# Two-layer trunk: sparse paged attention followed by a state-space layer

A Trainium2 kernel in Tile, and a series of changes to it. Each change is traced through the code, then its result is given.

Each linear layer streams weight blocks by SP DMA, splits weights and activations into high and low F32R parts, and accumulates three matmuls per block in PSUM; `weave` interleaves its steps with a side generator. Starting beside the `wo` projection, `ssm_matrices` steps through `m_first` and `m_second` for 16 values of `m` and leaves three sets of matrices in DRAM: `dmi`, `dca` and `dT`. `m_first` multiplies powers of the transition into `mt` and `cat_`, and `m_second` transposes `mt`, multiplies `b8` by `cat_` into `kall`, and stores the results. Later `evac_u` forms chunk states, `scan` carries them from chunk to chunk, and `y_first` adds the `tm` and `cm` terms that `y_second` turns into `dy`. Tracked accesses to the tiles order the engines and the DMAs, and a pool slot is reused only after every access to its earlier tile has ended.

## The inputs

The reference program's inputs, by name, type and shape:

~~~text
x_prompt: float32 [1, 512, 2048]
x_sample: float32 [8, 4, 2048]
cache_k: float32 [1, 160, 128, 4, 128]
cache_v: float32 [1, 160, 128, 4, 128]
cache_kidx: float32 [1, 160, 128, 64]
state_ssm_re: float32 [1, 8, 128, 64]
state_ssm_im: float32 [1, 8, 128, 64]
page_table: int32 [8, 16]
p_prompt: float32 [2, 1, 512, 256]
p_sample: float32 [2, 8, 4, 256]
norm_w: float32 [2, 2048]
final_norm_w: float32 [2048]
rel_bias: float32 [32, 16]
attn_w_in: float32 [1, 2048, 6224]
attn_w_out: float32 [1, 2048, 2048]
ssm_w_in: float32 [1, 2048, 4096]
ssm_lambda_re: float32 [1, 128, 64]
ssm_lambda_im: float32 [1, 128, 64]
ssm_log_dt: float32 [1, 128]
ssm_b_re: float32 [1, 128, 64, 16]
ssm_b_im: float32 [1, 128, 64, 16]
ssm_c_re: float32 [1, 128, 16, 64]
ssm_c_im: float32 [1, 128, 16, 64]
ssm_d: float32 [1, 2048]
ssm_w_glu: float32 [1, 2048, 2048]
ssm_b_glu: float32 [1, 2048]
ssm_w_out: float32 [1, 2048, 2048]
ple_norm_w: float32 [2, 2048]
ple_w_gate: float32 [2, 2048, 2048]
ple_w_proj: float32 [2, 256, 2048]
~~~

## The kernel

This version passes the check below. Parts that the changes do not touch are left out, as marked.

~~~python
import math
from contextlib import ExitStack, nullcontext
import numpy as np
import concourse.bass as bass
import concourse.tile as tile
from concourse import mybir
from concourse.bass import IndirectOffsetOnAxis, ds
from concourse._compat import with_exitstack
F32 = mybir.dt.float32
F32R = mybir.dt.float32r
BF16 = mybir.dt.bfloat16
I32 = mybir.dt.int32
AF = mybir.ActivationFunctionType
ALU = mybir.AluOpType
AX = mybir.AxisListType
PSUM = bass.MemoryType.PSUM
P = 128
D = 2048
KB = 16
SEQ = 512
NB = 8
TS = 4
T = 544
HT = 272
PAST = 2048
NPOOL = 160
NPG = 16
TOPK_P = 128
TOPK_S = 256
EPS = 1e-6
BIG = 1e30
INADM = -3.0e38
FILL = -3.2e38
MARK = -3.4e38
QSC = 128 ** -0.5
LS = PAST + 32
W = 192
def _lay_cols(a):
    k, n = a.shape
    return np.ascontiguousarray(a.reshape(k // P, P, n // P, P).transpose(2, 1, 0, 3))
def _perm1():
    order = []
    for kr in range(8):
        k = 7 - kr
        if k < 4:
            order += [SEQ + 4 * b + k for b in range(NB)]
        order += [8 * c + k for c in range(64)]
    return np.array(order)
# ... lines 49 to 142 left out
OUT_SHAPES = [(KB, P, T), (4, P, T), (4, P, T), (64, T), (2, P, 64), (2, P, 64, NB)]
# ... lines 144 to 158 left out
def trunk(ctx: ExitStack, tc: tile.TileContext, a: dict, outs: list, upto: int = 99, dbg: dict = None):
# ... lines 160 to 163 left out
    def opn(st, name, bufs=1, side="left"):
        return st.enter_context(tc.tile_pool(name=name, bufs=bufs, side=side, reuse_waits="tile"))
# ... lines 166 to 169 left out
    def open_psum(st, lin, one):
        psum[:] = [st.enter_context(tc.tile_pool(name=f"{n}{lin}", bufs=b, space=PSUM, reuse_waits="tile"))
                   for n, b in (("plin", lin), ("pps", one))]
    def bank(name):
        return psum[1].tile([P, 512], F32, name=name, tag="ps")
    def lin2(name):
        return psum[0].tile([P, 2, 512], F32, name=name, tag="lin")
    ps0 = ctx.enter_context(ExitStack())
    open_psum(ps0, 3, 2)
    def mm(out, lhsT, rhs, start, stop):
        pe.matmul(out, lhsT=lhsT, rhs=rhs, start=start, stop=stop)
    ca = const.tile([P, CA_N], F32, name="ca")
    ident = ca[:, CA_ID:CA_ID + P]
    nw = const.tile([P, KB, 6], F32, name="nw")
    act.dma_start(nw, a["nw"])
    rstd = const.tile([P, T], F32, name="rstd")
    nrm = const.tile([P, 3, 5], F32, name="nrm")
    pool.memset(nrm, 1.0)
    act.activation(nrm[:, 0], nrm[:, 1], AF.Square)
    def halves(t):
        return t.rearrange("p (c n) -> p c n", c=2)
    rstd2 = halves(rstd)
    def new_x(pl=None):
        return ((pl or xpool[0]).tile([P, T], F32R, name="xh", tag="xh"),
                (pl or xpool[0]).tile([P, T], F32R, name="xl", tag="xl"))
    last_x = [None]
    def split(x, src, wcol=None):
        xh, xl = x
        if wcol is None:
            act.activation(xh, src, AF.Copy)
            dve.tensor_tensor(xl, src, xh.bitcast(F32), op=ALU.subtract)
        else:
            last_x[0] = act.activation(xh, src, AF.Copy, scale=wcol).ins
            dve.scalar_tensor_tensor(xl, src, wcol, xh.bitcast(F32), op0=ALU.mult, op1=ALU.subtract)
        return x
    def make_x(src, wcol=None, pl=None):
        return split(new_x(pl), src, wcol)
    last_w = [None]
    def load_w(src, shape):
        n = shape[0] * shape[1]
        raw = wp.tile([P, 1024], F32, name="wraw", tag="wraw", bufs=2)
        hi = wp.tile([P, 1024], F32R, name="whi", tag="whi")
        lo = wp.tile([P, 1024], F32R, name="wlo", tag="wlo")
        last_w[0] = sp.dma_start(raw[:, :n].rearrange("p (k m) -> p k m", k=shape[0]), src).ins
        act.activation(hi[:, :n], raw[:, :n], AF.Copy)
        dve.tensor_tensor(lo[:, :n], raw[:, :n], hi[:, :n].bitcast(F32), op=ALU.subtract)
        return (hi[:, :n].rearrange("p (k m) -> p k m", k=shape[0]),
                lo[:, :n].rearrange("p (k m) -> p k m", k=shape[0]))
    def mm3(outs2, wh, wl, x, first, last):
        xh, xl = x
        for n, (w_, x_) in enumerate(((wh, xh), (wh, xl), (wl, xh))):
            for c in range(2):
                mm(outs2[c], w_, x_[:, c * HT:(c + 1) * HT], first and n == 0, last and n == 2)
    def linear(wsrc, X, nblk, evac, M=P, first=None, split_last=False):
        for m in range(nblk):
            ps = lin2("lin")
# ... lines 226 to 244 left out
    def wblk(w):
        return lambda m, hf: w[m][:, hf * 8:(hf + 1) * 8, :]
    def weave(main, side, rate, drain=True):
        due = 0.0
        for i, _ in enumerate(main):
            due += rate(i) / 4 if callable(rate) else rate / 4
            while due >= 1.0:
                next(side, None)
                due -= 1.0
        if drain:
            for _ in side:
                pass
    def run(gen):
        for _ in gen:
            pass
    def chain(*gens):
        for g in gens:
            yield from g
    def tmp(name):
        return tpool[0].tile([P, T], F32, name=name, tag="t")
    class Norm:
        def __init__(self, *accs):
            self.accs = accs
            self.seen = set()
        def add(self, src, which=0, cc=slice(0, T), warm=False):
            acc, eng = self.accs[which], (dve, pool)[which]
            if which not in self.seen:
                self.seen.add(which)
                act.activation(acc, src, AF.Square)
            else:
                sq = tmp("sq")
                act.activation(sq[:, cc], src[:, cc], AF.Square)
                if warm:
                    act.activation(nrm[:, 1, :1], sq[:, cc.start:cc.start + 1], AF.Sqrt)
                eng.tensor_tensor(acc[:, cc], acc[:, cc], sq[:, cc], op=ALU.add)
# ... lines 280 to 310 left out
    def unit(name):
        return up.tile([P, T], F32, name=name, tag="u")
# ... lines 313 to 318 left out
    qpad = ac.tile([P, NB, 4, 32], F32, name="qpad")
# ... lines 320 to 328 left out
    n0 = Norm(*[n0p.tile([P, T], F32, name=f"nacc{i}") for i in range(2)])
# ... lines 330 to 346 left out
    negid = ac.tile([P, P], BF16, name="negid")
    dve.tensor_scalar(negid, ident, BIG, None, op0=ALU.mult)
    nsel = [ac.tile([P, 128 * (tt + 1)], BF16, name=f"nsel{tt}") for tt in range(4)]
    expd = ac.tile([P, 4, P], BF16, name="expd")
    zb = ac.tile([P, P], BF16, name="zb")
    pool.memset(zb, 0.0)
    nsel_s = ac.tile([P, 544], BF16, name="nsel_s")
    pti = ac.tile([P, NB * NPG], I32, name="pti")
    sp.dma_start(pti, bass.AP(tensor=a["pt"].tensor, offset=a["pt"].offset, ap=[[0, P], [1, NB * NPG]]))
    idk = ac.tile([P, NB * NPG], I32, name="idk")
    dve.tensor_scalar(idk, pti, 128.0, ca[:, CA_ROW:CA_ROW + 1], op0=ALU.mult, op1=ALU.add)
    idi = ac.tile([P, 4, NPG], I32, name="idi")
# ... lines 359 to 363 left out
    HS = P * 384
    kw = tmp("kw")
    kz = [ac2.tile([P, T], F32, name=f"kz{i}") for i in range(2)]
    cb = ac2.tile([P, CB_OH], F32, name="cb")
# ... lines 368 to 370 left out
    zt = ac2.tile([P, 8], F32, name="zt")
    pool.memset(zt, 0.0)
    def tables():
# ... lines 374 to 379 left out
        rb = ac2.tile([32, 16], F32, name="rb")
# ... lines 381 to 388 left out
    def evac_ki(m, ps):
        dve.tensor_tensor(halves(kw[:80]), ps, rstd2[:80], op=ALU.mult)
        act.copy(kz[0][0:64], kw[0:64])
        pool.dma_start(kz[1][64:128], kw[0:64])
        pool.dma_start(o_ki, kw[0:64])
    run(linear(wki, X, 1, evac_ki, M=80, first=first))
    qi = [upq.tile([P, T], F32, name=f"qi{m}", tag="qi") for m in range(8)]
    def evac_qi(m, ps):
        dve.tensor_tensor(halves(qi[m]), ps, rstd2, op=ALU.mult)
# ... lines 398 to 401 left out
    def pt_(name=None):
        cnt[0] += 1
        return pq.tile([P, W], F32, name=f"pq{cnt[0]}" if name is None else name)
    def tt(o, x, y, op):
        ops.append(lambda: dve.tensor_tensor(o, x, y, op=op))
        return o
    def tsc(o, x, s1, s2, op0, op1=None):
        if op1 is None:
            ops.append(lambda: dve.tensor_scalar(o, x, s1, None, op0=op0))
        else:
            ops.append(lambda: dve.tensor_scalar(o, x, s1, s2, op0=op0, op1=op1))
        return o
    MAGIC = 12582912.0
    M_, A_, S_ = ALU.mult, ALU.add, ALU.subtract
    ni = pq.tile([P, W], I32, name="ni")
    def horner(o, x, cs):
        tsc(o, x, cs[0], cs[1], M_, A_)
        for c in cs[2:]:
            tt(o, o, x, M_)
            tsc(o, o, c, None, A_)
        return o
    tn, tr, tq = pt_(), pt_(), pt_()
    def expf(o, x):
        tsc(o, x, -87.0, 88.0, ALU.max, ALU.min)
        tsc(tn, o, 1.0 / math.log(2.0), MAGIC, M_, A_)
        tsc(tn, tn, MAGIC, None, S_)
        tsc(tr, tn, -0.693359375, None, M_)
        tt(tr, tr, o, A_)
        tsc(tq, tn, 2.12194440e-4, None, M_)
        tt(tr, tr, tq, A_)
        horner(o, tr, [1.0 / math.factorial(n) for n in range(8, -1, -1)])
        tsc(tn, tn, 127.0, 8388608.0, A_, M_)
        ops.append(lambda: dve.tensor_copy(ni, tn))
        return tt(o, o, ni.bitcast(F32), M_)
    lam = pq.tile([P, 3, W], F32, name="lam")
# ... lines 437 to 443 left out
    tt(ang, lim, dt_, M_)
    tsc(tn, ang, 1.0 / (2 * math.pi), MAGIC, M_, A_)
    tsc(tn, tn, MAGIC, None, S_)
    for cw in (6.28125, 1.9350051879882812e-3, 3.019916050561733e-7):
        tsc(tq, tn, -cw, None, M_)
        tt(ang, ang, tq, A_)
    tsc(ang, ang, 0.25, None, M_)
    sn, cs, x2 = pt_(), pt_(), pt_()
# ... lines 452 to 456 left out
    for _ in range(2):
        tt(tq, sn, sn, M_)
        tt(sn, sn, cs, M_)
        tsc(sn, sn, 2.0, None, M_)
        tsc(cs, tq, -2.0, 1.0, M_, A_)
    rec = pq.tile([P, 16, 240], F32, name="rec")
    v12 = lambda x: x.rearrange("p (m w) -> p m w", m=16)
# ... lines 464 to 474 left out
    tt(tq, lim, lim, M_)
    tt(den, den, tq, A_)
    ops.append(lambda: dve.reciprocal(den, den))
    tsc(am1, ar, -1.0, None, A_)
    cov = lambda r: rec[:, :, 216 + 12 * r:228 + 12 * r]
    tt(co[0], am1, lre, M_)
    tt(tq, ai, lim, M_)
    tt(co[0], co[0], tq, A_)
    tt(cov(0), v12(co[0]), v12(den), M_)
    tt(co[1], ai, lre, M_)
# ... lines 485 to 488 left out
    dpa = tc.dram_tile([2, P, 3, 64], F32, name="dpa")
    sg, nsg = ca[:, CA_SG:CA_SG + 1], ca[:, CA_NSG:CA_NSG + 1]
    def powers():
        t3, a3, b3 = v12(tq), v12(ar), v12(ai)
        for n in range(2, 9):
# ... lines 494 to 499 left out
            dve.tensor_tensor(t3, pi_, a3, op=M_)
            dve.tensor_tensor(wi, wi, t3, op=A_)
            if n in (4, 8):
                e3 = pq.tile([P, 3, 16, 4], F32, name=f"e3_{n}")
# ... lines 504 to 508 left out
        r9 = lambda r: rec[:, :, 108 * r:108 * r + 108].rearrange("p m (n w) -> p m n w", w=12)[:, :, :, 4:]
        dve.tensor_scalar(cov(1)[:, :, 4:], cov(1)[:, :, 4:], sg, None, op0=M_)
        dve.tensor_scalar(r9(0), r9(0), nsg, None, op0=M_)
        dve.tensor_scalar(r9(1), r9(1), -1.0, None, op0=M_)
        pool.dma_start(drec.rearrange("m p c -> p m c"), rec)
    def zero_fill(kr):
        off = kr * 10240 + (72 if kr >= 4 else 0)
        sp.dma_start(bass.AP(tensor=dus.tensor, offset=dus.offset + off, ap=[[80, P], [P * 640, KB], [1, 8]]),
                     zt[:, None].to_broadcast([P, KB, 8]))
        if kr == 7:
            return
        n = (7 - kr) * 16
        sp.dma_start(bass.AP(tensor=dT.tensor, offset=dT.offset + kr * 2048, ap=[[P, 16], [P * P, P], [1, n]]),
                     kz[0][64:80, None, :n].to_broadcast([16, P, n]))
    def param_ops():
        for op in ops:
            op()
            yield
        yield from powers()
    params = param_ops()
    weave(linear(wblk(a["wqi"]), X, 8, evac_qi, first=qi_first), params, 19)
    prm.close()
    ps0.close()
    open_psum(ctx, 2, 4)
    ip = opn(st0, "ip")
    ip2 = opn(st0, "ip2", 2)
    def prompt_scores():
        wtok, sc = [], []
        for tt in range(1, 4):
            wps = bank("wps")
            pe.transpose(wps[:, :80], kw[:80, tt * P:(tt + 1) * P], ident[:80, :80])
            w_ = ip.tile([P, 16], F32, name=f"wtok{tt}")
            act.activation(w_, wps[:, 64:80], AF.Copy, scale=1.0 / 32)
            wtok.append(w_)
        def scores(tt):
            S = P * (tt + 1)
            s = ip2.tile([P, 512], F32, name="sc")[:, :S]
            sc.append(s)
            for h in range(16):
                qps = bank("qps")
                mm(qps[:, :S], qi[h // 2][:, tt * P:(tt + 1) * P], kz[h % 2][:, :S], True, True)
                rl = ip2.tile([P, 512], F32, name="rl")
                act.activation(rl[:, :S], qps[:, :S], AF.Relu)
                wcol = wtok[tt - 1][:, h:h + 1]
                if h == 0:
                    dve.tensor_scalar(s[:, :S - P], rl[:, :S - P], wcol, None, op0=ALU.mult)
                    dve.scalar_tensor_tensor(s[:, S - P:], rl[:, S - P:S], wcol, cb[:, CB_M0:CB_M0 + P],
                                             op0=ALU.mult, op1=ALU.add)
                else:
                    dve.scalar_tensor_tensor(s, rl[:, :S], wcol, s, op0=ALU.mult, op1=ALU.add)
                if h % 2:
                    yield
        def select(tt):
            s = sc[tt - 1]
            for r in range(TOPK_P // 8):
                m8 = ip2.tile([P, 8], F32, name="m8")
                dve.max(m8, s)
                dve.match_replace(s, m8, s, MARK)
                if r % 2:
                    yield
            dve.tensor_scalar(nsel[tt], s, MARK, None, op0=ALU.is_gt)
        yield from chain(scores(1), scores(2), select(1), scores(3), select(2), select(3))
    def sample_scores():
        qbd = ip.tile([P, 4, P], F32, name="qbd")
        pool.memset(qbd, 0.0)
        qis = ip2.tile([P, 512], F32, name="rl")[:, :256].rearrange("p (m c) -> p m c", m=8)
        for m in range(8):
            pool.tensor_copy(qis[:, m, :], qi[m][:, SEQ:T])
        for h2 in range(2):
            sps = bank("sps")
            mm(sps[:, :256], cb[:, CB_S0 + h2 * P:CB_S0 + (h2 + 1) * P], qis.rearrange("p m c -> p (m c)"), True, True)
            sv = sps[:, :256].rearrange("p (m r e t) -> p r e m t", m=8, r=4, e=2)
            for b2 in range(2):
                rows = slice(64 * b2, 64 * b2 + 64)
                for pr in range(4):
                    act.copy(qbd[rows, pr, 64 * b2:64 * b2 + 64].rearrange("p (m e t) -> p e m t", m=8, e=2)[:, h2],
                             sv[rows, pr, b2])
        yield
        wps = bank("wps")
        mm(wps[:, :32], cb[:80, CB_REP:CB_REP + P], kw[:80, SEQ:T], True, True)
        wbf = ip.tile([P, 160], F32, name="wbd")
        pool.memset(wbf, 0.0)
        dve.scalar_tensor_tensor(wbf.rearrange("p (a b) -> p a b", a=4)[:, :, :8],
                                 wps[:, :32].rearrange("p (a b) -> p a b", a=4), 1.0 / 32,
                                 cb[:, None, CB_WM:CB_WM + 8].to_broadcast([P, 4, 8]), op0=ALU.mult, op1=ALU.mult)
        kn = ip.tile([P, 32], F32, name="kn")
        pool.tensor_tensor(kn, kz[0][:, SEQ:T], kz[1][:, SEQ:T], op=ALU.add)
        ssc = ip.tile([P, 544], F32, name="ssc")
        pool.memset(ssc[:, 512:], FILL)
        yield
        acc = bank("sacc")
        for pr in range(4):
            rl = []
            for c in range(4):
                kt = ip2.tile([P, 544], F32, name="kit", bufs=5)[:, :512]
# ... lines 604 to 617 left out
        rl = ip2.tile([P, 512], F32, name="rl")[:, :P]
# ... lines 619 to 623 left out
        wk = ip.tile([P, 544], F32, name="wk")
        lst = ip.tile([P, 256], F32, name="lst")
# ... lines 626 to 634 left out
        two = lambda tag: [ip2.tile([P, 512], F32, name=tag)[:32].rearrange("p (l k) -> p l k", l=2) for _ in range(2)]
# ... lines 636 to 647 left out
        tr = ip.tile([32, 2], F32, name="tr")
# ... lines 649 to 652 left out
        trb = ip.tile([P, 2], F32, name="trb")
# ... lines 654 to 656 left out
        eq, cum = wk, ip2.tile([P, 544], F32, name="kit", bufs=5)
# ... lines 658 to 682 left out
    def evac_q(h, ps):
        q.append(unit(f"q{h}"))
        dve.scalar_tensor_tensor(halves(q[h]), ps, -QSC, rstd2, op0=ALU.mult, op1=ALU.mult)
        g, r = h // 4, h % 4
        src = q[h][:, SEQ:T].rearrange("p (b e t) -> p e b t", e=2, t=4)
        dst = qpad.rearrange("p (b e) g (f t r) -> p e f g r b t", e=2, f=2, t=4)
        for e in range(2):
            pool.tensor_copy(dst[:, e, e, g, r], src[:, e])
# ... lines 691 to 708 left out
    vtok = sgo.tile([P, 4, 512], F32, name="vtok")
    vnew = sgo.tile([32, 512], F32, name="vnew")
    kT = [sgo.tile([P, T], F32, name=f"kT{g}") for g in range(4)]
    sgs = sgo.tile([P, KB, 32], F32, name="sgs")
    osamp = sgo.tile([P, KB, 32], F32, name="osamp")
    bS = sgo.tile([P, 256], F32, name="bS")
    bN = sgo.tile([P, 32], F32, name="bN")
# ... lines 716 to 720 left out
    def evac_k(m, ps):
        dve.tensor_tensor(halves(kT[m]), ps, rstd2, op=ALU.mult)
        sp.dma_start(o_k[m], kT[m])
    def evac_v(m, ps):
        v = tmp("v")
        dve.tensor_tensor(halves(v), ps, rstd2, op=ALU.mult)
        sp.dma_start(o_v[m], v)
        tp = bank("vtp")
        for tt in range(4):
            pe.transpose(tp[:, tt * P:(tt + 1) * P], v[:, tt * P:(tt + 1) * P], ident)
        act.copy(vtok[:, :, m * P:(m + 1) * P], tp.rearrange("p (a b) -> p a b", a=4))
        tp = bank("vtp")
        pe.transpose(tp[:32, :P], v[:, SEQ:T], ident)
        act.copy(vnew[:, m * P:(m + 1) * P], tp[:32, :P])
    def evac_gate(m, ps):
        g = tmp("g")
        dve.scalar_tensor_tensor(halves(g), ps, 0.5, rstd2, op0=ALU.mult, op1=ALU.mult)
        th = tmp("th")
        act.activation(th, g, AF.Tanh)
        dve.scalar_tensor_tensor(g, th, 1.0, g, op0=ALU.add, op1=ALU.mult)
        sp.dma_start(dsg[m], g)
        pool.tensor_copy(sgs[:, m, :], g[:, SEQ:T])
    paged = []
    def load_page(src, b, j, dst):
        col = b * NPG + j
        if j % 2 == 0:
            pool.indirect_dma_start(dst, None, src, IndirectOffsetOnAxis(ap=idk[:, col:col + 1], axis=0))
            return
        cm = tc.issue_after(paged[-8].ins) if len(paged) >= 8 else nullcontext()
        with cm:
            pg = sp.value_load(pti[0:1, col:col + 1], min_val=0, max_val=NPOOL - 1)
        paged.append(sp.dma_start(dst, src.rearrange("(n p) e -> n p e", p=P)[ds(pg, 1)].rearrange("o p e -> (o p) e")))
    def load_chunk(src, pr, c, name):
        tiles = []
        for b2 in range(2):
            t = kv(name)
            for j in range(2):
                load_page(src, 2 * pr + b2, 2 * c + j, t[:, j, :])
            tiles.append(t)
        return tiles
    def kv(name):
        return ap_.tile([P, 2, 512], F32, name=name, tag="kv", bufs=4)
    def pair(pr):
        L = ap_.tile([P, LS], F32, name="L", bufs=1)
        mx = ap_.tile([P, 8], F32, name="mx")
# ... lines 766 to 798 left out
        for c in range(10):
            if c < 9:
                n = 2 if c < 8 else 1
                tp = bank("stp")
                pt_ = ap_.tile([P, 2, P], F32, name="pt")
# ... lines 804 to 827 left out
        for b2 in range(2):
            ot = ap_.tile([P, 2, P], F32, name="pt")[:, 0]
# ... lines 830 to 842 left out
    bias = [hp.tile([P, 512], F32, name=f"bias{i}", bufs=1) for i in range(3)]
    for b in bias:
        pool.memset(b[:, :256], 0.0)
    def parts(src, name):
        hi, lo = (hp.tile([P, src.shape[-1]], F32R, name=f"{name}{i}") for i in range(2))
        act.activation(hi, src, AF.Copy)
        pool.tensor_tensor(lo, src, hi.bitcast(F32), op=ALU.subtract)
        return hi, lo
    kparts = [None]
    def head(h):
# ... lines 853 to 859 left out
        sg = hp.tile([P, SEQ], F32, name="sg")
        sp.dma_start(sg, dsg[h][:, :SEQ])
        pT = hp.tile([P, 4, 512], F32, name="pT")
        st = hp.tile([P, 3, 4], F32, name="st")
        prs = []
        for tt in range(4):
            S = P * (tt + 1)
# ... lines 867 to 875 left out
            pr_ = hp.tile([P, 512], F32, name="pr", bufs=8)
# ... lines 877 to 884 left out
        for tt in range(4):
            S = P * (tt + 1)
            tp = bank("tp")
            for s in range(tt + 1):
                pe.transpose(tp[:, s * P:(s + 1) * P], prs[tt][:, s * P:(s + 1) * P], ident)
            act.copy(pT[:, :tt + 1, tt * P:(tt + 1) * P], tp[:, :S].rearrange("p (a b) -> p a b", b=P))
            yield
        op = bank("op")
        for s in range(4):
            mm(op[:, s * P:], vtok[:, s, g * P:(g + 1) * P], pT[:, s, s * P:], s == 0, s == 3)
            if s == 1:
                yield
        dve.tensor_tensor(q[h][:, :SEQ], op, sg, op=ALU.mult)
        yield
    wo_first = [load_w(wblk(a["wo"])(0, hf), (8, P)) for hf in range(2)]
    hs = [head(h) for h in range(16)]
    for i in range(18):
        for _ in range(4):
            for d in range(3):
                if 0 <= i - d < 16 and (d < 2 or _ < 2):
                    next(hs[i - d], None)
    for h in range(16):
        pool.tensor_tensor(q[h][:, SEQ:], osamp[:, h, :], sgs[:, h, :], op=ALU.mult)
# ... lines 908 to 911 left out
    XO = [make_x(q[h]) for h in range(16)]
    f0 = l0.enter_context(ExitStack())
    tpool[0] = opn(f0, "tu2", 5)
    pre = ctx.enter_context(ExitStack())
    pc = opn(pre, "pc")
    pw = opn(pre, "pw", 2)
    sd = pc.tile([P, 32], F32, name="sd")
    sp.dma_start(sd, a["sd"])
    dmi = tc.dram_tile([KB, P, 2, 4, P], F32, name="dmi")
    dca = tc.dram_tile([KB, P, 8, P], F32, name="dca")
    ptt = lambda o, x, y, op: pool.tensor_tensor(o, x, y, op=op)
    def m_first(m):
        rc = pw.tile([P, 240], F32, name="rc")
        sp.dma_start(rc, drec[m])
        pws = [rc[:, 108 * r:108 * r + 108].rearrange("p (n w) -> p n w", w=12) for r in range(2)]
        co = [rc[:, 216 + 12 * r:228 + 12 * r] for r in range(2)]
        g4, g8 = slice(4 * m, 4 * m + 4), slice(8 * m, 8 * m + 8)
        b1 = pw.tile([P, 2, 4, 16], F32, name="b1")
        sp.dma_start(b1, a["b1"][:, :, g4])
        b2 = pw.tile([P, 2, 8, 16], F32, name="b2")
        sp.dma_start(b2, a["b2"][:, :, g8])
        c2 = pw.tile([P, 2, 8, 16], F32, name="c2")
        sp.dma_start(c2, a["c2"][:, :, g8])
        bb = pw.tile([P, 2, 4, 16], F32, name="bb")
        tb = pw.tile([P, 4, 16], F32, name="tb", bufs=1)
        cb_ = lambda r: co[r][:, :4, None].to_broadcast([P, 4, 16])
        ptt(bb[:, 0], cb_(0), b1[:, 0], M_)
        ptt(tb, cb_(1), b1[:, 1], M_)
        ptt(bb[:, 0], bb[:, 0], tb, S_)
        ptt(bb[:, 1], cb_(0), b1[:, 1], M_)
        ptt(tb, cb_(1), b1[:, 0], M_)
        ptt(bb[:, 1], bb[:, 1], tb, A_)
        mt = pw.tile([P, 2, 4, P], F32, name="mt")
        tm = pw.tile([P, 4, P], F32, name="tm_", bufs=1)
        v4 = lambda x: x.rearrange("p g (k j) -> p g k j", k=8)
        pb = lambda t_: t_[:, 0:8, :4].rearrange("p k g -> p g k")[..., None].to_broadcast([P, 4, 8, 16])
        bbb = lambda r: bb[:, r, :, None, :].to_broadcast([P, 4, 8, 16])
        o = lambda r: v4(mt[:, r])
        t4 = v4(tm)
        tt_ = lambda o_, x, y, op: dve.tensor_tensor(o_, x, y, op=op)
        tt_(o(0), pb(pws[0]), bbb(0), M_)
        tt_(t4, pb(pws[1]), bbb(1), M_)
        tt_(o(0), o(0), t4, S_)
        tt_(o(1), pb(pws[0]), bbb(1), M_)
        tt_(t4, pb(pws[1]), bbb(0), M_)
        tt_(o(1), o(1), t4, A_)
        yield
        b8 = pw.tile([P, 9, 16], F32, name="b8")
        t8 = pw.tile([P, 8, 16], F32, name="t8", bufs=1)
        pool.memset(b8[:, 8], 0.0)
        cw = lambda r: co[r][:, 4:, None].to_broadcast([P, 8, 16])
        ptt(b8[:, :8], cw(0), b2[:, 0], M_)
        ptt(t8, cw(1), b2[:, 1], M_)
        ptt(b8[:, :8], b8[:, :8], t8, A_)
        cat_ = pw.tile([P, 8, 9, 16], F32, name="cat")
        tct = pw.tile([P, 9, 16], F32, name="tct")
        for g in range(8):
            pg = lambda t_: t_[:, :, 4 + g, None].to_broadcast([P, 9, 16])
            ptt(cat_[:, g], pg(pws[0]), c2[:, 0, g, None, :].to_broadcast([P, 9, 16]), M_)
            ptt(tct, pg(pws[1]), c2[:, 1, g, None, :].to_broadcast([P, 9, 16]), M_)
            ptt(cat_[:, g], cat_[:, g], tct, A_)
        yield mt, b8, cat_
    kall = [None]
    def m_second(m, mt, b8, cat_):
        sp.dma_start(dca[m], cat_[:, :, 1:9, :].rearrange("p g k j -> p g (k j)"))
        mo = pw.tile([P, 2, 4, P], F32, name="mo", bufs=1)
        for r in range(2):
            tp = bank("mtp")
            for gp in range(4):
                pe.transpose(tp[:, gp * P:(gp + 1) * P], mt[:, r, gp, :], ident)
            act.copy(mo[:, r], tp.rearrange("p (g c) -> p g c", g=4))
        sp.dma_start(dmi[m], mo)
        yield
        if m % 8 == 0:
            kall[0] = pc.tile([P, 16, P], F32, name="kall")
        ka = kall[0]
        kp = bank("kp")
        for g in range(8):
            i, qq = g % 4, g // 4
            mm(kp[32 * i:32 * i + 32, qq * P:(qq + 1) * P],
               b8.rearrange("p g j -> p (g j)")[:, 16 * g:16 * g + 32],
               cat_[:, g, 0:8, :].rearrange("p k j -> p (k j)"), True, True)
        q0 = 2 * (m % 8)
        act.copy(ka[:, q0:q0 + 2, :], kp[:, :256].rearrange("p (q c) -> p q c", q=2))
        for qq in range(2):
            dve.scalar_tensor_tensor(ka[:, q0 + qq, 0:16], ca[:, CA_I16:CA_I16 + 16],
                                     sd[:, 2 * m + qq:2 * m + qq + 1], ka[:, q0 + qq, 0:16], op0=M_, op1=A_)
        if m % 8 == 7:
            for i in range(4):
                for kr in range(8):
                    n = (kr + 1) * 16
                    off = (64 * (m // 8) + i) * P * P + kr * 2048 + (7 - kr) * 16
                    sp.dma_start(bass.AP(tensor=dT.tensor, offset=dT.offset + off,
                                         ap=[[P, 16], [4 * P * P, 16], [1, n]]),
                                 ka[32 * i:32 * i + 16, :, :n])
        yield
    def ssm_matrices():
        prev = iter(())
        for m in range(17):
            cur = m_first(m) if m < 16 else iter((None, None))
            next(cur)
            yield
            next(prev, None)
            yield
            res = next(cur)
            yield
            next(prev, None)
            yield
            prev = m_second(m, *res) if m < 16 else None
    n1 = Norm(tmp("nacc"))
    h1 = []
    def evac_o(m, ps):
        xu = unit("xr")
        sp.dma_start(xu, a["x"][m])
        dve.tensor_tensor(halves(xu), ps, halves(xu), op=ALU.add)
        n1.add(xu)
        h1.append(xu)
    matrices = ssm_matrices()
    weave(linear(wblk(a["wo"]), XO, 16, evac_o, first=wo_first), matrices, 2.6, drain=False)
    if "h1" in dbg:
        for m in range(16):
            sp.dma_start(dbg["h1"][m], h1[m])
    if upto <= 1:
        return
    def ple(l, hin, ncol, emit, side=iter(())):
        nm = emit["norm"]
        Xh = [make_x(hin[k], nw[:, k, ncol:ncol + 1]) for k in range(KB)]
# ... lines 1039 to 1041 left out
        for k in range(2):
            pu = tmp("pu")
            sp.dma_start(pu, a["p"][l, k])
            px.append(make_x(pu, pl=pxp))
        r2 = halves(nm.rstd(tmp("rstd")))
        proj = [None]
        def evac(m, ps, cols=(0, 1)):
            if m % 4 == 0:
                proj[0] = load_w(a["wpp"][l, m // 4], (2, 512))
            wh, wl = proj[0]
            cs = slice((m % 4) * P, (m % 4 + 1) * P)
            pps_ = [bank("pp") for _ in cols]
            for k in range(2):
                for n, (i, j) in enumerate(((0, 0), (0, 1), (1, 0))):
                    for c, t in zip(cols, pps_):
                        mm(t[:, :HT], proj[0][i][:, k, cs], px[k][j][:, c * HT:(c + 1) * HT],
                           k == 0 and n == 0, k == 1 and n == 2)
            at = slice(cols[0] * HT, (cols[-1] + 1) * HT)
            g = tmp("pg")
            dve.scalar_tensor_tensor(halves(g)[:, cols[0]:cols[-1] + 1], ps, 0.5, r2[:, cols[0]:cols[-1] + 1],
                                     op0=ALU.mult, op1=ALU.mult)
            act.activation(g[:, at], g[:, at], AF.Tanh)
            for c, t in zip(cols, pps_):
                cc = slice(c * HT, (c + 1) * HT)
                dve.scalar_tensor_tensor(g[:, cc], g[:, cc], 1.0, t[:, :HT], op0=ALU.add, op1=ALU.mult)
            emit["out"](m, g, hin[m], at)
        weave(linear(wblk(a["wpg"][l]), Xh, 16, evac, split_last=l == 1), side, 3)
        pxs.close()
    n2 = Norm(tmp("nacc"))
    h2 = []
    def out0(m, g, h, cc):
# ... lines 1073 to 1092 left out
    X = [make_x(h2[k], nw[:, k, 1:2]) for k in range(KB)]
# ... lines 1094 to 1098 left out
    tpool[0] = opn(ss, "tu3", 4)
    sw = opn(ss, "sw", 2)
    Hh = [sc_.tile([P, 2, 32, 73], F32, name=f"Hb{i}") for i in range(2)]
    h0c = sc_.tile([P, 2, 64, NB], F32, name="h0c")
    Sh = [sc_.tile([P, 2, 32, NB], F32, name=f"Ss{i}") for i in range(2)]
    A4, A8 = sc_.tile([P, 3, 64], F32, name="A4"), sc_.tile([P, 3, 64], F32, name="A8")
    def scan_inputs():
        with tc.issue_after(last_w[0]):
            sp.dma_start(h0c, a["h0"])
            sp.dma_start(A4, dpa[0])
            sp.dma_start(A8, dpa[1])
        for i in range(2):
            pool.tensor_copy(Hh[i][:, :, :, 0:8], h0c[:, :, 32 * i:32 * i + 32])
            pool.memset(Hh[i][:, :, :, 8:9], 0.0)
    def evac_u(m, ps):
        if m == 3:
            scan_inputs()
        u = tmp("u")
        dve.tensor_tensor(halves(u), ps, rstd2, op=ALU.mult)
        base = dus.offset + m * P * 640
        dst = lambda off, kr0, n: bass.AP(tensor=dus.tensor, offset=base + kr0 * 10240 + off,
                                          ap=[[80, P], [10240, 4], [1, n]])
        lo = u[:, 0:256].rearrange("p (k c) -> p k c", k=4)
        hi = u[:, 256:544].rearrange("p (k c) -> p k c", k=4)
# ... lines 1123 to 1125 left out
        uR = sw.tile([P, 8, 80], F32, name="uR")
        sp.dma_start(uR, dus[m])
        mi = sw.tile([P, 2, 4, P], F32, name="mi")
        sp.dma_start(mi, dmi[m])
        for ri in range(2):
            sb = bank("sb")
            for gp in range(4):
                for e in range(2):
                    mm(sb[64 * e:64 * e + 64, gp * 72:(gp + 1) * 72], mi[:, ri, gp, 64 * e:64 * e + 64],
                       uR[:, 2 * gp + e, 8:80], True, True)
            sv = sb[:, :288].rearrange("p (g c) -> p g c", g=4)
            mg = slice(4 * (m % 8), 4 * (m % 8) + 4)
            act.copy(Hh[m // 8][:, ri, mg, 9:73], sv[:, :, :64])
            act.copy(Sh[m // 8][:, ri, mg, :], sv[:, :, 64:72])
    dhs = tc.dram_tile([P, P, 72], F32, name="dhs")
    def scan(i):
        Hb, Ss = Hh[i], Sh[i]
        gs = slice(32 * i, 32 * i + 32)
        for c in range(9, 72):
            t1 = sw.tile([P, 2, 32], F32, name="t1")
            t2 = sw.tile([P, 2, 32], F32, name="t2")
            dve.tensor_tensor(t1, A8[:, 0:1, gs].to_broadcast([P, 2, 32]), Hb[:, :, :, c], op=ALU.mult)
            dve.tensor_tensor(t2, A8[:, 1:3, gs], Hb[:, ::-1, :, c], op=ALU.mult)
            dve.tensor_tensor(t1, t1, t2, op=ALU.add)
            dve.tensor_tensor(Hb[:, :, :, c + 1], Hb[:, :, :, c + 1], t1, op=ALU.add)
            yield
        for ri in range(2):
            for e in range(2):
                sp.dma_start(bass.AP(tensor=dhs.tensor, offset=dhs.offset + (64 * i + e) * P * 72 + ri * 64 * 72,
                                     ap=[[72, 64], [2 * P * 72, 32], [1, 72]]),
                             Hb[64 * e:64 * e + 64, ri, :, 0:72])
        fin = sc_.tile([P, 2, 32], F32, name=f"fin{i}")
        dve.tensor_copy(fin, Hb[:, :, :, 72])
        sp.dma_start(o_sp.rearrange("r p g -> p r g")[:, :, gs], fin)
        for ri in range(2):
            t1 = tmp("st1")[:, :256].rearrange("p (g b) -> p g b", b=NB)
            dve.tensor_tensor(t1, A4[:, 0, gs, None].to_broadcast([P, 32, NB]), h0c[:, ri, gs], op=ALU.mult)
            dve.tensor_tensor(Ss[:, ri], Ss[:, ri], t1, op=ALU.add)
            dve.tensor_tensor(t1, A4[:, 1 + ri, gs, None].to_broadcast([P, 32, NB]), h0c[:, 1 - ri, gs], op=ALU.mult)
            dve.tensor_tensor(Ss[:, ri], Ss[:, ri], t1, op=ALU.add)
        sp.dma_start(o_ss.rearrange("r p g b -> p r g b")[:, :, gs].rearrange("p r g b -> p r (g b)"),
                     Ss.rearrange("p r g b -> p r (g b)"))
        yield
    scan0, scan1 = scan(0), scan(1)
    weave(linear(wblk(a["wu"]), X, 16, evac_u), scan0, lambda i: 8 if i >= 31 else 0, drain=False)
    dy = tc.dram_tile([KB, P, T], F32, name="dy")
    def y_first(m):
        uR = sw.tile([P, 8, 80], F32, name="uR")
        sp.dma_start(uR, dus[m])
        hR = sw.tile([P, 8, 72], F32, name="hR")
        sp.dma_start(hR, dhs[8 * m:8 * m + 8].rearrange("g p c -> p g c"))
        tm = sw.tile([P, 8, P], F32, name="tm")
        sp.dma_start(tm, dT[8 * m:8 * m + 8].rearrange("g p c -> p g c"))
        cm = sw.tile([P, 8, P], F32, name="cm")
        sp.dma_start(cm, dca[m])
        yield
        yt = sw.tile([72, 8, P], F32, name="yt")
        for hf in range(2):
            yb = bank("yb")
            for gi in range(4):
                g = 4 * hf + gi
                mm(yb[:72, gi * P:(gi + 1) * P], uR[:, g, 0:72], tm[:, g, :], True, False)
                mm(yb[:72, gi * P:(gi + 1) * P], hR[:, g, :], cm[:, g, :], False, True)
            act.copy(yt.rearrange("p k (g j) -> p g k j", g=8)[:, 4 * hf:4 * hf + 4],
                     yb[:72, :].rearrange("p (g k j) -> p g k j", g=4, k=8))
            yield yt
    def y_second(m, yt):
        yu = tmp("yu")
        for part in range(2):
            tb = bank("ytp")
            for i in range(4):
                k = 7 - (4 * part + i)
                pe.transpose(tb[:, i * 72:(i + 1) * 72], yt[:, k, :], ident[:72, :72])
            tv = tb[:, :288].rearrange("p (k c) -> p k c", k=4)
            if part == 0:
                act.copy(yu[:, 0:256].rearrange("p (k c) -> p k c", k=4), tv[:, :, 8:])
            else:
                act.copy(yu[:, 256:544].rearrange("p (k c) -> p k c", k=4), tv)
        t = tmp("yg")
        act.activation(t, yu, AF.Square)
        dve.tensor_scalar(t, t, 0.044715, 1.0, op0=ALU.mult, op1=ALU.add)
        dve.tensor_tensor(t, t, yu, op=ALU.mult)
        act.activation(t, t, AF.Tanh, scale=math.sqrt(2.0 / math.pi))
        dve.scalar_tensor_tensor(yu, t, 1.0, yu, op0=ALU.add, op1=ALU.mult)
        sp.dma_start(dy[m], yu)
    def outputs():
        run(scan0)
        yt = None
        nxt = y_first(0)
        next(nxt)
        for m in range(16):
            cur = nxt
            if m == 7:
                run(scan1)
            if m < 15:
                nxt = y_first(m + 1)
                next(nxt)
            for hf in range(2):
                yt_ = next(cur)
                for _ in range(5):
                    next(scan1, None)
                yield
            if yt is not None:
                y_second(m - 1, yt)
            yt = yt_
            yield
        y_second(15, yt)
    def evac_g1(m, ps):
        g = tmp("g")
        dve.scalar_tensor_tensor(halves(g), ps, 0.5, rstd2, op0=ALU.mult, op1=ALU.mult)
        th = tmp("th")
        act.activation(th, g, AF.Tanh)
        dve.scalar_tensor_tensor(g, th, 1.0, g, op0=ALU.add, op1=ALU.mult)
        sp.dma_start(dsg[m], g)
# ... lines 1240 to 1245 left out
    XY = []
    for k in range(KB):
        yu = tmp("yl")
        sp.dma_start(yu, dy[k])
        XY.append(make_x(yu))
    bh = const.tile([P, KB], F32, name="bh")
    dve.tensor_scalar(bh, nw[:, :, 5], 0.5, None, op0=ALU.mult)
    z = []
    def evac_glu(m, ps):
        sg = tmp("sgl")
        sp.dma_start(sg, dsg[m])
        yu = tmp("yl")
        sp.dma_start(yu, dy[m])
        u = unit("z")
        act.activation(halves(u), ps, AF.Tanh, bias=bh[:, m:m + 1], scale=0.25)
        dve.scalar_tensor_tensor(u, u, 1.0, yu, op0=ALU.add, op1=ALU.mult)
        dve.scalar_tensor_tensor(u, u, 0.25, sg, op0=ALU.mult, op1=ALU.mult)
        z.append(u)
    run(linear(wblk(a["wglu"]), XY, 16, evac_glu))
    XZ = [make_x(z[k]) for k in range(KB)]
    n3 = Norm(tmp("nacc"))
    h3 = []
    def evac_o1(m, ps):
        hu = unit("h3")
        sp.dma_start(hu, dh1[m])
        dve.tensor_tensor(halves(hu), ps, halves(hu), op=ALU.add)
        n3.add(hu)
        h3.append(hu)
    run(linear(wblk(a["wo1"]), XZ, 16, evac_o1))
    n4 = Norm(tmp("nacc"))
    rf = l1f.tile([P, T], F32, name="rf")
    def out1(m, g, h, cc):
        dve.scalar_tensor_tensor(h[:, cc], g[:, cc], 0.5, h[:, cc], op0=ALU.mult, op1=ALU.add)
        n4.add(h, cc=cc, warm=m == 15)
        act.activation(h[:, cc], h[:, cc], AF.Copy, scale=nw[:, m, 4:5])
        if m == 15:
            n4.rstd(rf, cc.start, cc.stop)
    ple(1, h3, 3, {"norm": n3, "out": out1})
    yo = opn(l1, "yo", 14)
    for c in range(2):
        cc = slice(c * HT, (c + 1) * HT)
        for m in range(0, 16, 2):
            y2 = yo.tile([P, 2, HT], F32, name="y2")
            for i in range(2):
                (dve if c else pool).tensor_tensor(y2[:, i], h3[m + i][:, cc], rf[:, cc], op=ALU.mult)
            (act if c and m % 4 else sp).dma_start(o_y[m:m + 2].rearrange("m p t -> p m t")[:, :, cc], y2)
def kernel(**inputs):
    import concourse.bacc as _bacc
# ... lines 1294 to 1296 left out
    for name, v in lay_inputs(inputs).items():
        arrays[f"in_{name}_dram"] = v
        args[name] = nc.dram_tensor(f"in_{name}_dram", v.shape, mybir.dt.from_np(v.dtype), kind="ExternalInput").ap()
    outs = [nc.dram_tensor(f"out_{i}_dram", s, F32, kind="ExternalOutput").ap() for i, s in enumerate(OUT_SHAPES)]
# ... lines 1301 to 1305 left out
~~~

## The check

Each version is built for the chip and then run in the instruction-level simulator with its race detector on. The run must end, and the outputs must be finite and agree with the reference within bounds. A version can fail by a data race (a PSUM bank conflict among them), a semaphore race, a deadlock, NaN or inf, wrong values, a read of memory that it has not written, or a refusal by the build. The simulator fills memory that was never written with NaN and refuses most reads of bytes that still belong to an earlier tile. Tile gives a tile its slot at its first write; tiles of one tag take their slots in the order in which the code first writes them, while other ready work may be reordered; a deadlock over slots is found when the kernel is built.

## Change 1, to the kernel above

~~~diff
--- before.py
+++ after.py
@@ -964,12 +964,17 @@
         ptt(t8, cw(1), b2[:, 1], M_)
         ptt(b8[:, :8], b8[:, :8], t8, A_)
         cat_ = pw.tile([P, 8, 9, 16], F32, name="cat")
-        tct = pw.tile([P, 9, 16], F32, name="tct")
-        for g in range(8):
-            pg = lambda t_: t_[:, :, 4 + g, None].to_broadcast([P, 9, 16])
-            ptt(cat_[:, g], pg(pws[0]), c2[:, 0, g, None, :].to_broadcast([P, 9, 16]), M_)
-            ptt(tct, pg(pws[1]), c2[:, 1, g, None, :].to_broadcast([P, 9, 16]), M_)
-            ptt(cat_[:, g], cat_[:, g], tct, A_)
+        for hf in range(2):
+            gs = slice(4 * hf, 4 * hf + 4)
+            tct = pw.tile([P, 4, 9, 16], F32, name="tct", bufs=1)
+            pg = lambda t_: (t_[:, :, 4 + 4 * hf:8 + 4 * hf].rearrange("p n g -> p g n")[..., None]
+                             .to_broadcast([P, 4, 9, 16]))
+            cg = lambda r: c2[:, r, gs, None, :].to_broadcast([P, 4, 9, 16])
+            tt_(cat_[:, gs], pg(pws[0]), cg(0), M_)
+            tt_(tct, pg(pws[1]), cg(1), M_)
+            tt_(cat_[:, gs], cat_[:, gs], tct, A_)
+            if hf == 0:
+                yield
         yield mt, b8, cat_
     kall = [None]
     def m_second(m, mt, b8, cat_):
@@ -982,8 +987,8 @@
             act.copy(mo[:, r], tp.rearrange("p (g c) -> p g c", g=4))
         sp.dma_start(dmi[m], mo)
         yield
-        if m % 8 == 0:
-            kall[0] = pc.tile([P, 16, P], F32, name="kall")
+        if m % 4 == 0:
+            kall[0] = pc.tile([P, 8, P], F32, name="kall", bufs=2)
         ka = kall[0]
         kp = bank("kp")
         for g in range(8):
@@ -991,33 +996,40 @@
             mm(kp[32 * i:32 * i + 32, qq * P:(qq + 1) * P],
                b8.rearrange("p g j -> p (g j)")[:, 16 * g:16 * g + 32],
                cat_[:, g, 0:8, :].rearrange("p k j -> p (k j)"), True, True)
-        q0 = 2 * (m % 8)
+        q0 = 2 * (m % 4)
         act.copy(ka[:, q0:q0 + 2, :], kp[:, :256].rearrange("p (q c) -> p q c", q=2))
         for qq in range(2):
             dve.scalar_tensor_tensor(ka[:, q0 + qq, 0:16], ca[:, CA_I16:CA_I16 + 16],
                                      sd[:, 2 * m + qq:2 * m + qq + 1], ka[:, q0 + qq, 0:16], op0=M_, op1=A_)
-        if m % 8 == 7:
-            for i in range(4):
-                for kr in range(8):
-                    n = (kr + 1) * 16
-                    off = (64 * (m // 8) + i) * P * P + kr * 2048 + (7 - kr) * 16
-                    sp.dma_start(bass.AP(tensor=dT.tensor, offset=dT.offset + off,
-                                         ap=[[P, 16], [4 * P * P, 16], [1, n]]),
-                                 ka[32 * i:32 * i + 16, :, :n])
+        if m % 4 == 3:
+            stores.extend((m // 4, ka, i, kr) for i in range(4) for kr in range(8))
         yield
+    stores = []
+    def store_some(n):
+        for part, ka, i, kr in stores[:n]:
+            w_ = (kr + 1) * 16
+            off = (32 * part + i) * P * P + kr * 2048 + (7 - kr) * 16
+            sp.dma_start(bass.AP(tensor=dT.tensor, offset=dT.offset + off,
+                                 ap=[[P, 16], [4 * P * P, 8], [1, w_]]),
+                         ka[32 * i:32 * i + 16, :, :w_])
+        del stores[:n]
     def ssm_matrices():
         prev = iter(())
         for m in range(17):
-            cur = m_first(m) if m < 16 else iter((None, None))
-            next(cur)
-            yield
-            next(prev, None)
-            yield
+            cur = m_first(m) if m < 16 else iter((None, None, None))
+            for part in range(2):
+                next(cur)
+                store_some(2)
+                yield
+                next(prev, None)
+                store_some(1)
+                yield
             res = next(cur)
             yield
-            next(prev, None)
+            prev = m_second(m, *res) if m < 16 else None
+        while stores:
+            store_some(2)
             yield
-            prev = m_second(m, *res) if m < 16 else None
     n1 = Norm(tmp("nacc"))
     h1 = []
     def evac_o(m, ps):
~~~

The change computes `cat_` in two halves on the vector engine, replaces the 16-block `kall` by 8-block tiles in two buffers, and queues the writes to `dT` in `stores`, issued a few per step. Two things are to be checked: whether all queued reads of a `kall` tile can finish before a later tile needs its slot, and whether `store_some` fills every block of `dT` that `y_first` reads.

`stores.extend(...)` adds 4 × 8 = 32 entries per tile, and each trip of `for m in range(17)` pops 2 + 1 + 2 + 1 = 6. The first tile is queued in trip 4, where one entry goes; 19 have gone after trip 7, 25 after trip 8, and 30 when trip 9 runs `m_second(8)`, whose `act.copy` needs the first tile's slot. The two stores left stand later in the code, but they read blocks finished at `m == 3` and need nothing from the third tile, so they issue while the copy waits. At `m_second(12)` 22 of the second tile's stores have gone; the other ten also read only finished blocks.

Block `2 * (m % 4) + qq` lands in group 32 * (m // 4) + i + 4 * block, which is 8m + 4qq + i = 8m + g. Four parts of 32 groups make 128. Row band `kr` receives columns (7 - kr) * 16 to 127, and `zero_fill` writes the columns below them. `while stores:` runs until the queue is empty, so `tm` reads only written blocks.

Verdict: it passes the check.

Result: the version passed the check.

## Change 2, on top of change 1

~~~diff
--- before.py
+++ after.py
@@ -1001,8 +1001,8 @@
         for qq in range(2):
             dve.scalar_tensor_tensor(ka[:, q0 + qq, 0:16], ca[:, CA_I16:CA_I16 + 16],
                                      sd[:, 2 * m + qq:2 * m + qq + 1], ka[:, q0 + qq, 0:16], op0=M_, op1=A_)
-        if m % 4 == 3:
-            stores.extend((m // 4, ka, i, kr) for i in range(4) for kr in range(8))
+        if m % 8 == 7:
+            stores.extend((m // 8, ka, i, kr) for i in range(4) for kr in range(8))
         yield
     stores = []
     def store_some(n):
~~~

The change queues the stores of `ka` once every eight values of `m`, with `m // 8` as the part, while `kall` is still allocated every four. Two things are to be checked: whether every `kall` tile is queued in `stores` before `kall[0]` moves on, and whether the offsets `32 * part + i` send the queued blocks to their own groups and cover all that `y_first` reads of `dT`.

`kall[0]` takes a new tile at `m` = 0, 4, 8 and 12, and `ka` is whatever `kall[0]` holds in that call of `m_second`. The condition `m % 8 == 7` holds at `m` = 7 and 15, where `ka` is the second and the fourth tile. The first and third tiles are filled, but no entry of `stores` ever names them.

The queued `part` is `m // 8`, so 0 and 1. `off` starts at group 32 * part + i and steps four groups eight times, which gives groups 0 to 31 and 32 to 63. No store reaches groups 64 to 127. There `zero_fill` writes only columns 0 to (7 - kr) * 16 - 1 of each row band, which leaves 256 × 36 = 9,216 of a group's 16,384 entries unwritten.

The blocks of `m` = 4 to 7 also land in groups 0 to 31, which belong to `m` = 0 to 3; those are finite and would show only in the final comparison. `y_first(8)` is the first to load groups 64 to 71 into `tm`, and it reads the NaN fill of `dT`.

Verdict: it produces NaN or inf.

Result: the version produced NaN or inf.

~~~text
NonfiniteError: dT_325 has 73728 nan elements, 56.25%
~~~

## Change 3, to the kernel above

~~~diff
--- before.py
+++ after.py
@@ -973,7 +973,7 @@
         yield mt, b8, cat_
     kall = [None]
     def m_second(m, mt, b8, cat_):
-        sp.dma_start(dca[m], cat_[:, :, 1:9, :].rearrange("p g k j -> p g (k j)"))
+        sp.dma_start(dca[m], cat_[:, :, 0:8, :].rearrange("p g k j -> p g (k j)"))
         mo = pw.tile([P, 2, 4, P], F32, name="mo", bufs=1)
         for r in range(2):
             tp = bank("mtp")
~~~

The change stores positions 0 to 7 of `cat_` into `dca[m]` instead of positions 1 to 8. Two things are to be checked: whether the powers at these positions are the ones that `cm` must apply to the states in `hR`, and whether the matmuls that add the `tm` and `cm` terms in `y_first` still refer to the same output step in each column.

`kp` is built from `cat_[:, g, 0:8, :]`, and the direct term from `sd` goes to `ka[:, q0 + qq, 0:16]`, so position 0 is lag 0. The stores put lag 0 of row band `kr` in column band 7 - kr, so that band holds input step 7 - kr. `mt` gives band `kr` position `kr`; the last step, in band 0, enters at lag 0, and a column of `Hb` is the state at a chunk's end. `hR` therefore lies one step before the first output step, and step k needs position k + 1. The new `dca` gives it position k.

Both matmuls in `y_first` add into the same columns of `yb`, where band k of `tm` belongs to step k. Band k of `cm` now adds the state's term for step k - 1, one power short. Column 8 escapes because `pool.memset(Hh[i][:, :, :, 8:9], 0.0)` clears it, but columns 9 to 71 carry states, and sample columns 0 to 7 carry `h0c` into each of their four steps. Those sums are wrong.

Verdict: it gives wrong values.

Result: the version gave wrong values.

~~~text
output 0 (1, 512, 2048): relative error 5.709e-03 (under 2e-2 is asked for); farthest at (0, 8, 299): -35.29848861694336 for -32.53572082519531
output 1 (8, 4, 2048): relative error 9.070e-02 (under 2e-2 is asked for); farthest at (6, 0, 1170): 46.43716812133789 for 71.75335693359375
output 2 (1, 1, 512, 4, 128): relative error 8.306e-07 (under 2e-2 is asked for); farthest at (0, 0, 275, 2, 117): -8.9533052444458 for -8.95327091217041
output 3 (1, 1, 512, 4, 128): relative error 8.350e-07 (under 2e-2 is asked for); farthest at (0, 0, 243, 3, 83): -7.939188480377197 for -7.939223289489746
output 4 (1, 1, 512, 64): relative error 8.292e-07 (under 2e-2 is asked for); farthest at (0, 0, 11, 32): 9.472951889038086 for 9.472980499267578
[cut]
~~~

## Change 4, on top of change 1

~~~diff
--- before.py
+++ after.py
@@ -987,8 +987,8 @@
             act.copy(mo[:, r], tp.rearrange("p (g c) -> p g c", g=4))
         sp.dma_start(dmi[m], mo)
         yield
-        if m % 4 == 0:
-            kall[0] = pc.tile([P, 8, P], F32, name="kall", bufs=2)
+        if m % 8 == 0:
+            kall[0] = pc.tile([P, 16, P], F32, name="kall")
         ka = kall[0]
         kp = bank("kp")
         for g in range(8):
@@ -996,21 +996,21 @@
             mm(kp[32 * i:32 * i + 32, qq * P:(qq + 1) * P],
                b8.rearrange("p g j -> p (g j)")[:, 16 * g:16 * g + 32],
                cat_[:, g, 0:8, :].rearrange("p k j -> p (k j)"), True, True)
-        q0 = 2 * (m % 4)
+        q0 = 2 * (m % 8)
         act.copy(ka[:, q0:q0 + 2, :], kp[:, :256].rearrange("p (q c) -> p q c", q=2))
         for qq in range(2):
             dve.scalar_tensor_tensor(ka[:, q0 + qq, 0:16], ca[:, CA_I16:CA_I16 + 16],
                                      sd[:, 2 * m + qq:2 * m + qq + 1], ka[:, q0 + qq, 0:16], op0=M_, op1=A_)
-        if m % 4 == 3:
-            stores.extend((m // 4, ka, i, kr) for i in range(4) for kr in range(8))
+        if m % 8 == 7:
+            stores.extend((m // 8, ka, i, kr) for i in range(4) for kr in range(8))
         yield
     stores = []
     def store_some(n):
-        for part, ka, i, kr in stores[:n]:
+        for half, ka, i, kr in stores[:n]:
             w_ = (kr + 1) * 16
-            off = (32 * part + i) * P * P + kr * 2048 + (7 - kr) * 16
+            off = (64 * half + i) * P * P + kr * 2048 + (7 - kr) * 16
             sp.dma_start(bass.AP(tensor=dT.tensor, offset=dT.offset + off,
-                                 ap=[[P, 16], [4 * P * P, 8], [1, w_]]),
+                                 ap=[[P, 16], [4 * P * P, 16], [1, w_]]),
                          ka[32 * i:32 * i + 16, :, :w_])
         del stores[:n]
     def ssm_matrices():
~~~

The change returns `kall` to one 16-block tile per eight values of `m`, in a single buffer, and keeps the stores to `dT` queued and issued a few per step. Two things are to be checked: whether the queued reads of the first `kall` tile can all finish before the second tile's first write needs the slot, and whether the offsets from `64 * half + i` cover every block of `dT`.

`kall` has one slot in `pc` and two tiles, first written at `m` = 0 and `m` = 8. The first tile's 32 entries are queued in trip 8, by `m_second(7)`; one is popped there and 2 + 1 + 2 = 5 more in trip 9 before `m_second(8)` writes the second tile. So 26 stores stand in the code after an `act.copy` that must wait for all 32. They are popped as one in trip 9, 24 in trips 10 to 13 and one in trip 14. Each names the first tile through the `ka` in its tuple, complete since `m == 7`, and needs no value of the second tile and no PSUM bank that the waiting copies hold. They are ready work and issue while the copy waits, so no circle closes.

Block q = 2 * (m % 8) + qq goes to group 64 * half + i + 4q = 8m + 4qq + i. With 16 blocks, four `i` and two halves this is 128 groups. In row band `kr`, the `w_` = (kr + 1) * 16 columns and `zero_fill`'s (7 - kr) * 16 make 128, and `while stores:` empties the queue.

Verdict: it passes the check.

Result: the version passed the check.

## Change 5, on top of change 1

~~~diff
--- before.py
+++ after.py
@@ -518,7 +518,7 @@
         if kr == 7:
             return
         n = (7 - kr) * 16
-        sp.dma_start(bass.AP(tensor=dT.tensor, offset=dT.offset + kr * 2048, ap=[[P, 16], [P * P, P], [1, n]]),
+        sp.dma_start(bass.AP(tensor=dT.tensor, offset=dT.offset + kr * 2048 + P - n, ap=[[P, 16], [P * P, P], [1, n]]),
                      kz[0][64:80, None, :n].to_broadcast([16, P, n]))
     def param_ops():
         for op in ops:
@@ -970,15 +970,16 @@
             pg = lambda t_: (t_[:, :, 4 + 4 * hf:8 + 4 * hf].rearrange("p n g -> p g n")[..., None]
                              .to_broadcast([P, 4, 9, 16]))
             cg = lambda r: c2[:, r, gs, None, :].to_broadcast([P, 4, 9, 16])
-            tt_(cat_[:, gs], pg(pws[0]), cg(0), M_)
+            down = cat_[:, gs, ::-1]
+            tt_(down, pg(pws[0]), cg(0), M_)
             tt_(tct, pg(pws[1]), cg(1), M_)
-            tt_(cat_[:, gs], cat_[:, gs], tct, A_)
+            tt_(down, down, tct, A_)
             if hf == 0:
                 yield
         yield mt, b8, cat_
     kall = [None]
     def m_second(m, mt, b8, cat_):
-        sp.dma_start(dca[m], cat_[:, :, 1:9, :].rearrange("p g k j -> p g (k j)"))
+        sp.dma_start(dca[m], cat_[:, :, 0:8, :].rearrange("p g k j -> p g (k j)"))
         mo = pw.tile([P, 2, 4, P], F32, name="mo", bufs=1)
         for r in range(2):
             tp = bank("mtp")
@@ -995,12 +996,12 @@
             i, qq = g % 4, g // 4
             mm(kp[32 * i:32 * i + 32, qq * P:(qq + 1) * P],
                b8.rearrange("p g j -> p (g j)")[:, 16 * g:16 * g + 32],
-               cat_[:, g, 0:8, :].rearrange("p k j -> p (k j)"), True, True)
+               cat_[:, g, 1:9, :].rearrange("p k j -> p (k j)"), True, True)
         q0 = 2 * (m % 4)
         act.copy(ka[:, q0:q0 + 2, :], kp[:, :256].rearrange("p (q c) -> p q c", q=2))
         for qq in range(2):
-            dve.scalar_tensor_tensor(ka[:, q0 + qq, 0:16], ca[:, CA_I16:CA_I16 + 16],
-                                     sd[:, 2 * m + qq:2 * m + qq + 1], ka[:, q0 + qq, 0:16], op0=M_, op1=A_)
+            dve.scalar_tensor_tensor(ka[:, q0 + qq, 112:], ca[:, CA_I16:CA_I16 + 16],
+                                     sd[:, 2 * m + qq:2 * m + qq + 1], ka[:, q0 + qq, 112:], op0=M_, op1=A_)
         if m % 4 == 3:
             stores.extend((m // 4, ka, i, kr) for i in range(4) for kr in range(8))
         yield
@@ -1008,10 +1009,10 @@
     def store_some(n):
         for part, ka, i, kr in stores[:n]:
             w_ = (kr + 1) * 16
-            off = (32 * part + i) * P * P + kr * 2048 + (7 - kr) * 16
+            off = (32 * part + i) * P * P + kr * 2048
             sp.dma_start(bass.AP(tensor=dT.tensor, offset=dT.offset + off,
                                  ap=[[P, 16], [4 * P * P, 8], [1, w_]]),
-                         ka[32 * i:32 * i + 16, :, :w_])
+                         ka[32 * i:32 * i + 16, :, P - w_:])
         del stores[:n]
     def ssm_matrices():
         prev = iter(())
@@ -1191,35 +1192,27 @@
         cm = sw.tile([P, 8, P], F32, name="cm")
         sp.dma_start(cm, dca[m])
         yield
-        yt = sw.tile([72, 8, P], F32, name="yt")
+        yt = sw.tile([P, 8, 72], F32, name="yt")
         for hf in range(2):
             yb = bank("yb")
             for gi in range(4):
                 g = 4 * hf + gi
-                mm(yb[:72, gi * P:(gi + 1) * P], uR[:, g, 0:72], tm[:, g, :], True, False)
-                mm(yb[:72, gi * P:(gi + 1) * P], hR[:, g, :], cm[:, g, :], False, True)
-            act.copy(yt.rearrange("p k (g j) -> p g k j", g=8)[:, 4 * hf:4 * hf + 4],
-                     yb[:72, :].rearrange("p (g k j) -> p g k j", g=4, k=8))
+                mm(yb[:, gi * 72:(gi + 1) * 72], tm[:, g, :], uR[:, g, 0:72], True, False)
+                mm(yb[:, gi * 72:(gi + 1) * 72], cm[:, g, :], hR[:, g, :], False, True)
+            act.copy(yt[:, 4 * hf:4 * hf + 4], yb[:, :288].rearrange("p (g c) -> p g c", g=4))
             yield yt
     def y_second(m, yt):
-        yu = tmp("yu")
-        for part in range(2):
-            tb = bank("ytp")
-            for i in range(4):
-                k = 7 - (4 * part + i)
-                pe.transpose(tb[:, i * 72:(i + 1) * 72], yt[:, k, :], ident[:72, :72])
-            tv = tb[:, :288].rearrange("p (k c) -> p k c", k=4)
-            if part == 0:
-                act.copy(yu[:, 0:256].rearrange("p (k c) -> p k c", k=4), tv[:, :, 8:])
-            else:
-                act.copy(yu[:, 256:544].rearrange("p (k c) -> p k c", k=4), tv)
-        t = tmp("yg")
-        act.activation(t, yu, AF.Square)
+        t = sw.tile([P, 8, 72], F32, name="yg")
+        act.activation(t, yt, AF.Square)
         dve.tensor_scalar(t, t, 0.044715, 1.0, op0=ALU.mult, op1=ALU.add)
-        dve.tensor_tensor(t, t, yu, op=ALU.mult)
+        dve.tensor_tensor(t, t, yt, op=ALU.mult)
         act.activation(t, t, AF.Tanh, scale=math.sqrt(2.0 / math.pi))
-        dve.scalar_tensor_tensor(yu, t, 1.0, yu, op0=ALU.add, op1=ALU.mult)
-        sp.dma_start(dy[m], yu)
+        dve.scalar_tensor_tensor(t, t, 1.0, yt, op0=ALU.add, op1=ALU.mult)
+        for part, w_ in ((0, 64), (1, 72)):
+            for k in range(4):
+                rows = slice(64 * part + 16 * k, 64 * part + 16 * k + 16)
+                pool.dma_start(bass.AP(tensor=dy.tensor, offset=dy.offset + m * P * T + 256 * part + w_ * k,
+                                       ap=[[T, 16], [16 * T, 8], [1, w_]]), t[rows, :, 72 - w_:])
     def outputs():
         run(scan0)
         yt = None
~~~

The change reverses the order of powers in `cat_`, `dca` and `dT`, swaps the matmul operands in `y_first`, and writes `dy` straight from `t` without transposes. Two things are to be checked: whether the reversed slices, the term from `sd` and `zero_fill` give every column of `dT` and `dca` its right lag, and whether the eight stores per `m` put each row and column of `t` in its place in `dy`.

`down = cat_[:, gs, ::-1]` leaves power 8 - s at position s. `dca` takes positions 0 to 7, so its band c holds power 8 - c, what step 7 - c needs from the incoming state. `kp` takes 1 to 8, so band c of `ka` holds power 7 - c, and the `sd` term at `112:` meets power 0. The store for `kr` moves bands 7 - kr to 7 to column 0; band c of `dT` gets power kr - c, the lag from input step 7 - kr to step 7 - c. Its (kr + 1) * 16 columns and `zero_fill`'s (7 - kr) * 16, now ending at column 127, make 128.

The swapped matmuls put step 7 - c, lane j, in row 16c + j of `yb`, using 288 columns of one bank. Each pair closes before the next start, which clears written-bits and keeps data (the Trainium skill, "PSUM — Partial Sum Buffer"). The steps `[T, 16], [16 * T, 8]` send lane j of block g to row 16g + j of `dy`. Columns come to 4 × 64 + 4 × 72 = 544 = `T`; `72 - w_:` drops the eight sample columns for steps 7 to 4.

Verdict: it passes the check.

Result: the version passed the check.
